# A change to a kernel

A Trainium2 kernel in Tile for eight cores. Each change is traced through the code before it is run; then its result is given, and at the end why.

## The inputs

From the reference program:

~~~python
D_MODEL = 1024
BATCH = 1
SEQ = 1024
DEPTH = 1
DEC_BATCH = 1
DEC_SEQ = 256
PAST_LEN = 128
F32 = jnp.float32
N_MIXERS = 4
EXPAND = 2
E_WIDTH = EXPAND * D_MODEL
NORM_EPS = 1e-6
CHUNK = 64
HG_DK = 128
HG_HEADS = E_WIDTH // HG_DK
HG_DV = E_WIDTH // HG_HEADS
HY_EMB = 33
HY_BANDS = (HY_EMB - 1) // 2
HY_FH = 64
HY_INNER = 2
HY_SHORT = 3
HY_FAST_DECAY = 0.3
HY_SLOW_DECAY = 1.5
HY_TARGET = 1e-2
HY_FILTER_SCALE = 0.05
RT_HEADS = 4
RT_QK = D_MODEL
RT_DK = RT_QK // RT_HEADS
RT_DV = E_WIDTH // RT_HEADS
RT_ROPE_BASE = 10000.0
LRU_CONV = 4
LRU_BLOCKS = 16
LRU_BS = E_WIDTH // LRU_BLOCKS
LRU_C = 8.0
N_HG = len(range(0, DEPTH, N_MIXERS))
N_HY = len(range(1, DEPTH, N_MIXERS))
N_RT = len(range(2, DEPTH, N_MIXERS))
N_LRU = len(range(3, DEPTH, N_MIXERS))
kernel_name = 'hybrid_bidir_interleaved_encoder'
~~~

The reference program's inputs, by name, type and shape, before any split over the cores:

~~~text
x_prompt: bfloat16 [1, 1024, 1024]
x_sample: bfloat16 [1, 256, 1024]
c_prompt: bfloat16 [1, 1024]
c_sample: bfloat16 [1, 1024]
ada_w: bfloat16 [1, 1024, 3072]
ada_b: bfloat16 [1, 3072]
norm_g: bfloat16 [1, 1024]
final_g: bfloat16 [1024]
hg_lb: bfloat16 [2, 2048]
hg_w_in: bfloat16 [1, 1024, 10240]
hg_norm_g: bfloat16 [1, 128]
hg_w_out: bfloat16 [1, 2048, 1024]
hy_w_in: bfloat16 [0, 1024, 8192]
hy_b_in: bfloat16 [0, 8192]
hy_conv_w: bfloat16 [0, 3, 6144]
hy_conv_b: bfloat16 [0, 6144]
hy_f_w1: bfloat16 [0, 33, 64]
hy_f_b1: bfloat16 [0, 64]
hy_f_w2: bfloat16 [0, 2, 64, 64]
hy_f_b2: bfloat16 [0, 2, 64]
hy_f_wout: bfloat16 [0, 64, 4096]
hy_f_freq: bfloat16 [0, 64]
hy_skip: bfloat16 [0, 2048]
hy_w_out: bfloat16 [0, 2048, 1024]
rt_w_in: bfloat16 [0, 1024, 6144]
rt_gn_g: bfloat16 [0, 2048]
rt_w_out: bfloat16 [0, 2048, 1024]
lru_w_in: bfloat16 [0, 1024, 4096]
lru_conv_w: bfloat16 [0, 4, 2048]
lru_conv_b: bfloat16 [0, 2048]
lru_gate_w: bfloat16 [0, 2, 2, 16, 128, 128]
lru_gate_b: bfloat16 [0, 2, 2, 2048]
lru_lambda: bfloat16 [0, 2, 2048]
lru_w_out: bfloat16 [0, 2048, 1024]
~~~

## The kernel

This version passes the check below. Parts that the changes do not touch are left out, as marked.

~~~python
from contextlib import ExitStack
import numpy as np
import ml_dtypes
# ... lines 4 to 9 stand in the diff
U16 = mybir.dt.uint16
ACT = mybir.ActivationFunctionType
ALU = mybir.AluOpType
ALL8 = ("core_a", "core_b", "hbm")
GROUPS = [list(range(8))]
D = 1024
NTOK = 1280
NBLK = 10
NCH = 20
KT = 8
QSCALE = 2.0 ** -6
ONESV = 2.0 ** 12 / 128.0
EPS = 1e-6
# ... lines 23 to 25 left out
SQ_ENG = "avavavavav"
SET_E = "natural_log_exp_and_others"
SET_S = "sigmoid_and_others"
# ... lines 29 to 34 left out
def weave(main, side, start=0, every=1):
    side = list(side)
    for i, m in enumerate(main):
        m()
        if i >= start:
            for _ in range(every):
                if side:
                    side.pop(0)()
    for s in side:
        s()
def kernel(tc: tile.TileContext, ins: dict, outs: list) -> None:
# ... lines 46 to 57 left out
    pid = nc.sync.partition_id()
    with ExitStack() as es:
        pool = lambda name, bufs, **kw: es.enter_context(tc.tile_pool(name=name, bufs=bufs, **kw))
        cst = pool("cst", 1)
        wk = pool("wk", 2)
        wp = pool("wp", 1)
        psA = pool("psA", 3, space=bass.MemoryType.PSUM)
# ... lines 65 to 71 stand in the diff
        ep = early_es.enter_context(tc.tile_pool(name="early", bufs=1))
        cT = cst.tile([128, 2, 8], BF16, name="cT")
        nc.sync.dma_start(out=cT[:, 0, :], in_=ins["c_prompt"][0, :].rearrange("(p k) -> p k", p=128))
        nc.sync.dma_start(out=cT[:, 1, :], in_=ins["c_sample"][0, :].rearrange("(p k) -> p k", p=128))
        adaw = ep.tile([128, 8, 384], BF16, name="adaw")
        nc.sync.dma_start(out=adaw[:], in_=ins["ada_w"][0].rearrange("(p k) c -> p k c", p=128))
        ident = cst.tile([128, 128], BF16, name="ident")
        nc.sync.dma_start(out=ident[:], in_=ident_d[:, :])
        vecs = cst.tile([128, 128], BF16, name="vecs")
# ... lines 81 to 85 left out
        xt = [ep.tile([128, D], BF16, name=f"x{b}") for b in range(NBLK)]
        wseg = {}
        def load_x(b0, b1):
            for b in range(b0, b1):
                src = xp[0, b * 128:(b + 1) * 128, :] if b < 8 else xs[0, (b - 8) * 128:(b - 7) * 128, :]
                nc.sync.dma_start(out=xt[b][:], in_=src)
# ... lines 92 to 106 left out
        mask = cst.tile([128, 2, 128], U16, name="mask")
# ... lines 108 to 114 left out
        epst = cst.tile([128, 1], F32, name="epst")
        nc.vector.memset(epst[:], EPS)
        ce = cst.tile([128, 16], F32, name="ce")
        nc.scalar.activation(ce[:], cT[:].rearrange("p a b -> p (a b)"), ACT.Exp, scale=-1.0)
        nc.vector.tensor_scalar(ce[:], ce[:], 1.0, None, ALU.add)
        nc.vector.reciprocal(ce[:], ce[:])
        cs = cst.tile([128, 2, 8], BF16, name="cs")
        nc.vector.tensor_tensor(cs[:].rearrange("p a b -> p (a b)"), ce[:], cT[:].rearrange("p a b -> p (a b)"), ALU.mult)
        aps = psS.tile([128, 8], F32, name="aps", tag="s")
# ... lines 124 to 127 left out
        vps = psS.tile([128, 128], BF16, name="vps", tag="s")
        nc.tensor.transpose(vps[:], vecs[:], ident[:])
        vv = cst.tile([128, 16], F32, name="vv")
        nc.vector.tensor_copy(vv[:], vps[:, 0:16])
        adam = cst.tile([128, 3, 2], F32, name="adam")
        nc.vector.tensor_tensor(adam[:], aps[:, 0:6].rearrange("p (a b) -> p a b", b=2),
                                vv[:, 8:11].unsqueeze(2).to_broadcast([128, 3, 2]), ALU.add)
        modr = cst.tile([128, 8, 6], F32, name="modr")
# ... lines 136 to 151 stand in the diff
        dgs = {}
        ss = cst.tile([128, NBLK], F32, name="ss")
        def square(b):
            junk = ep.tile([128, D], BF16, name="junk", tag="junk", bufs=3)
# ... lines 156 to 166 stand in the diff
                dgs[b] = dg
        xcnt = [0]
        def xT_group(gi, k, wide):
            t0, n = TGS[gi]
            nb = n // 128
            sq = 0 if gi < 3 else 1
            if wide:
                pp, tg = ps_rot[rot[xcnt[0] % 8]]
            else:
                pp, tg = ps_rot[(1, 1, 2, 2, 3)[xcnt[0] % 5]]
            ps = pp.tile([128, 512], F32, name="xps", tag=tg)
            xcnt[0] += 1
            for j in range(nb):
                nc.tensor.matmul(ps[:, 128 * j:128 * j + 128], lhsT=xt[t0 // 128 + j][:, 128 * k:128 * k + 128],
                                 rhs=dgs[t0 // 128 + j][:], start=True, stop=True)
            if k % 2 == 0:
                nc.scalar.activation(hT[gi][:, k, :], ps[:, 0:n], ACT.Identity, scale=amul[:, k, sq:sq + 1], bias=shf[:, k, sq:sq + 1])
            else:
                nc.vector.tensor_scalar(hT[gi][:, k, :], ps[:, 0:n], amul[:, k, sq:sq + 1], shf[:, k, sq:sq + 1], ALU.mult, ALU.add)
# ... lines 186 to 214 stand in the diff
            ps = psA.tile([128, 512], F32, name="ps", tag="a")
            for k in range(8):
                nc.tensor.matmul(ps[:, 0:n], lhsT=w[:, k, c0:c0 + 128], rhs=hT[gi][:, k, :], start=(k == 0), stop=(k == 7))
            return ps[:, 0:n]
        def p_f(h, d, gi):
            t0, n = TGS[gi]
            ps = proj_mm(wseg["ff" if d == 0 else "fb"], 128 * h, gi)
            nc.scalar.activation(sgs[h, d][:, t0:t0 + n], ps, ACT.Sigmoid)
        def proj_wide(w, c0, wi):
            ps = psA.tile([128, 512], F32, name="ps", tag="a")
            for gi in WGS[wi][2]:
                o0, n = TGS[gi][0] - WGS[wi][0], TGS[gi][1]
                for k in range(8):
                    nc.tensor.matmul(ps[:, o0:o0 + n], lhsT=w[:, k, c0:c0 + 128], rhs=hT[gi][:, k, :], start=(k == 0), stop=(k == 7))
            return ps[:, 0:WGS[wi][1]]
        qs = {}
        def p_q(h, wi):
            t0, n, _ = WGS[wi]
            if h not in qs:
                qs[h] = sgp.tile([128, NTOK], BF16, name="qs", tag="qs")
            ps = proj_wide(wseg["q"], 128 * h, wi)
            sg = wk.tile([128, 512], F32, name="sgt", tag="sgt")
            nc.scalar.activation(sg[:, 0:n], ps, ACT.Sigmoid)
            nc.vector.scalar_tensor_tensor(qs[h][:, t0:t0 + n], ps, QSCALE, sg[:, 0:n], ALU.mult, ALU.mult)
        zr = {}
# ... lines 240 to 246 stand in the diff
        def mk_kk(h, d):
# ... lines 248 to 253 stand in the diff
        p_f(1, 0, 0)
        for k in range(8):
            xT_group(1, k, False)
        p_f(0, 1, 0)
# ... lines 258 to 267 stand in the diff
              [P(xT_group, 3, k, False) for k in range(8)], 0, 3)
        for d in range(2):
            p_f(0, d, 3)
# ... lines 271 to 291 stand in the diff
            for bb in range(2):
                b = 2 * b2 + bb
                gi = TG_OF[b]
                tl = b * 128 - TGS[gi][0]
                for k in range(8):
                    nc.tensor.matmul(ps[:, 256 * bb:256 * bb + 256], lhsT=hT[gi][:, k, tl:tl + 128], rhs=wseg["v"][:, k, :],
                                     start=(k == 0), stop=(k == 7))
            nc.scalar.activation(vfull[:, 2 * b2:2 * b2 + 2, :].rearrange("p b c -> p (b c)"), ps[:], ACT.Copy)
        fl = lambda ap: ap.rearrange("p c j -> p (c j)")
        nat = lambda t: t[:].rearrange("p (c h j) -> p h c j", h=2, j=32)
        c64 = lambda t: t[:].rearrange("p (c j) -> p c j", j=64)
        b2c = lambda t: t[:].rearrange("p (b c j) -> p b c j", c=2, j=64)
        bc64 = lambda ap: ap.unsqueeze(2).to_broadcast([128, NBLK, 64])
# ... lines 305 to 311 stand in the diff
            lr = hd.tile([128, 2, NCH], F32, name="lr", tag="lr", bufs=2)
            lq = hd.tile([128, 3, NBLK], F32, name="lq", tag="lq", bufs=2)
            x1 = hd.tile([128, NBLK, 2], BF16, name="x1", tag="x1", bufs=2)
            x2 = hd.tile([128, NBLK, 2], BF16, name="x2", tag="x2", bufs=2)
            x3 = hd.tile([128, 2, NBLK], BF16, name="x3", tag="x3", bufs=2)
            ww = hd.tile([128, NBLK], F32, name="ww", tag=f"ww{d}", bufs=2)
            two = lambda ap: ap.rearrange("p (b c) -> p b c", c=2)
            ctx = {}
            def s1():
                if d == 0:
                    nc.scalar.activation(gI[:], sg3[:, :, 32:64], ACT.Ln, scale=sc, bias=bi)
                    nc.vector.tensor_tensor_scan(fl(dd[:, 1]), rmask[:], fl(gI[:]), 0.0, ALU.mult, ALU.add)
                else:
                    nc.scalar.activation(gI[:], sg3[:, :, 0:32], ACT.Ln, scale=sc, bias=bi)
                    nc.vector.tensor_tensor_scan(fl(dd[:, 0])[:, ::-1], rmask[:], fl(gI[:])[:, ::-1], 0.0, ALU.mult, ALU.add)
            def s2():
                if d == 0:
                    nc.scalar.activation(gX[0][:, :, 0:31], sg3[:, :, 1:32], ACT.Ln, scale=sc, bias=bi)
                    nc.scalar.activation(gE[:], sg3[:, :, 0], ACT.Ln, scale=sc, bias=bi)
# ... lines 331 to 346 left out
            def s3():
# ... lines 348 to 356 left out
                nc.vector.tensor_tensor(kt[:], kks[h, d][:], ei[:], ALU.mult)
                nc.vector.tensor_tensor(b2c(kb)[:, :, f], b2c(kt)[:, :, f], bc64(x3[:, 0, :]), ALU.mult)
                nc.vector.tensor_tensor(b2c(kb)[:, :, l], b2c(kt)[:, :, l], bc64(x1[:, :, l]), ALU.mult)
                nc.gpsimd.tensor_copy(nat(kx[d])[:, d], nat(kt)[:, d])
                nc.vector.tensor_tensor(khx[:], b2c(kt)[:, :, f], bc64(x1[:, :, f]), ALU.mult)
                res.update(kt=kt, kb=kb, khx=khx, ww=ww)
            def s4():
                ee = hd.tile([128, NTOK], BF16, name="ee", tag="ee")
                nc.scalar.activation(nat(ee), dd[:], ACT.Exp)
                qt = hd.tile([128, NTOK], BF16, name=f"qt{d}", tag=f"qt{d}")
                qb = hd.tile([128, NTOK], BF16, name=f"qb{d}", tag=f"qb{d}", bufs=2)
                qhx = hd.tile([128, NBLK, 64], BF16, name=f"qhx{d}", tag=f"qhx{d}")
                nc.vector.tensor_tensor(qt[:], qs[h][:], ee[:], ALU.mult)
                nc.gpsimd.tensor_tensor(qhx[:], b2c(qt)[:, :, l], bc64(x2[:, :, l]), ALU.mult)
                nc.gpsimd.tensor_tensor(b2c(qb)[:, :, f], b2c(qt)[:, :, f], bc64(x2[:, :, f]), ALU.mult)
                nc.gpsimd.tensor_tensor(b2c(qb)[:, :, l], b2c(qt)[:, :, l], bc64(x3[:, 1, :]), ALU.mult)
                res.update(qt=qt, qb=qb, qhx=qhx)
            return [s1, s2, s3, s4]
        BG = ((0, 4), (4, 4), (8, 2))
        def att_kT(h, g):
            steps = []
            for d in range(2):
                kT = hd.tile([128, NBLK, 128], BF16, name=f"kT{d}", tag=f"kT{d}")
                g[d]["kT"] = kT
                for b0, nb in ((8, 2), (0, 4), (4, 4)) if d == 0 else ((8, 2), (4, 4), (0, 4)):
                    def f(d=d, b0=b0, nb=nb, kT=kT):
                        tp = psS.tile([128, 512], BF16, name="tp", tag="s")
                        for j in range(nb):
                            nc.tensor.transpose(tp[:, 128 * j:128 * j + 128], g[d]["kb"][:, 128 * (b0 + j):128 * (b0 + j) + 128], ident[:])
                        nc.scalar.activation(kT[:, b0:b0 + nb, :].rearrange("p b c -> p (b c)"), tp[:, 0:128 * nb], ACT.Copy)
                    steps.append(f)
            return steps
        def att_state(h, g):
            Sp = [hd.tile([128, NBLK, 128], BF16, name=f"Sp{d}", tag=f"Sp{d}") for d in range(2)]
            for d in range(2):
                g[d]["Sp"] = Sp[d]
            steps = []
            for bls in (((8, 0, 1, 2), (9, 7, 6, 5)), ((3, 4, 5, 6), (4, 3, 2, 1))):
                def fn(bls=bls):
                    us = []
                    for d in range(2):
                        ups = psU.tile([128, 4, 128], F32, name="ups", tag="u")
                        for jj, b in enumerate(bls[d]):
                            nc.tensor.matmul(ups[:, jj], lhsT=g[d]["kT"][:, b, :], rhs=vfull[:, b, 128 * h:128 * h + 128], start=True, stop=True)
                        us.append(ups)
                    for i in range(4):
                        for d in range(2):
                            b = bls[d][i]
                            U = us[d][:, i, :]
                            if b in ((0, 8) if d == 0 else (7, 9)):
                                nc.vector.tensor_copy(Sp[d][:, b, :], U)
                            else:
                                prv = b - 1 if d == 0 else b + 1
                                nc.vector.scalar_tensor_tensor(Sp[d][:, b, :], Sp[d][:, prv, :], g[d]["ww"][:, b:b + 1], U, ALU.mult, ALU.add)
                steps.append(fn)
            return steps
# ... lines 413 to 420 stand in the diff
                        for j in range(nb):
                            b = b0 + j
                            spb = sp[:, 128 * j:128 * j + 128]
                            for keys, hf in ((g[d]["kt"], 1 - d), (kx[d], d)):
                                for c in range(2):
                                    cs_ = slice(128 * b + 64 * c, 128 * b + 64 * c + 64)
                                    hs = slice(128 * b + 64 * c + 32 * hf, 128 * b + 64 * c + 32 * hf + 32)
                                    nc.tensor.matmul(spb[64 * c:64 * c + 64, 64 * c + 32 * hf:64 * c + 32 * hf + 32],
                                                     lhsT=keys[:, cs_], rhs=g[d]["qt"][:, hs], start=True, stop=True, skip_group_check=True)
                            sl_ = slice(128 * b + 64 * l, 128 * b + 64 * l + 64)
                            sf_ = slice(128 * b + 64 * f, 128 * b + 64 * f + 64)
                            cr = [(f, l, g[d]["khx"][:, b, :], g[d]["qhx"][:, b, :]),
                                  (l, f, g[d]["kb"][:, sl_], g[d]["qb"][:, sf_])]
# ... lines 434 to 450 stand in the diff
                    for j in range(nb):
# ... lines 452 to 458 stand in the diff
                                mms.append((128 * j, 128, g[d]["Sp"][:, prv, :], g[d]["qb"][:, 128 * b:128 * b + 128]))
                        for i, (o0, w, l, r) in enumerate(mms):
                            nc.tensor.matmul(ops[:, o0:o0 + w], lhsT=l, rhs=r, start=(i == 0), stop=(i == len(mms) - 1), skip_group_check=True)
                    o2 = wk.tile([128, 512], BF16, name="o2", tag="o2")
                    nc.scalar.activation(o2[:, 0:n], ops[:, 0:n], ACT.Square)
                    st.update(ops=ops, o2=o2)
                def fn_(b0=b0, nb=nb, n=n, st=st):
                    ms = psS.tile([128, 512], F32, name="ms", tag="s")
                    nc.tensor.matmul(ms[:, 0:n], lhsT=ones[:], rhs=st["o2"][:, 0:n], start=True, stop=True)
                    lnm = wk.tile([128, 512], F32, name="lnm", tag="sgt")
                    nc.scalar.activation(lnm[:, 0:n], ms[:, 0:n], ACT.Ln, bias=epst[:])
                    rs = wk.tile([128, 512], BF16, name="rs", tag="rs")
                    nc.scalar.activation(rs[:, 0:n], lnm[:, 0:n], ACT.Exp, scale=-0.5)
                    t = 128 if b0 < 8 else 32
                    v3 = lambda ap: ap.rearrange("p (s t) -> p s t", t=t)
                    if zg is None:
                        nc.vector.tensor_tensor(og_view(h, b0, nb), v3(st["ops"][:, 0:n]), v3(rs[:, 0:n]), ALU.mult)
                    else:
                        nc.vector.tensor_tensor(og_view(h, b0, nb), v3(st["oz"][:, 0:n]), v3(rs[:, 0:n]), ALU.mult)
                def fz_(b0=b0, n=n, st=st):
                    oz = wk.tile([128, 512], BF16, name="oz", tag="oz")
                    nc.vector.tensor_tensor(oz[:, 0:n], st["ops"][:, 0:n], zg()[:, 128 * b0:128 * b0 + n], ALU.mult)
                    st.update(oz=oz)
                steps.append((fo_, fn_, fz_ if zg is not None else (lambda: None)))
            return steps
        nc.scalar.preload_act_table_set(SET_E)
        gA, gB = [{}, {}], [{}, {}]
        g0, g1 = gating(0, 0, gA[0]), gating(0, 1, gA[1])
        g0[0]()
        g0[1]()
        p_z(0, 0)
# ... lines 490 to 503 stand in the diff
            zs = hd.tile([128, NTOK], BF16, name="zs", tag="zs")
            nc.scalar.activation(zs[:], zr[h][:], ACT.Sigmoid)
            zg = hd.tile([128, NTOK], BF16, name=f"zg{h}")
            nc.vector.scalar_tensor_tensor(zg[:], zr[h][:], ngs[:], zs[:], ALU.mult, ALU.mult)
# ... lines 508 to 524 stand in the diff
        g1[0]()
        g1[1]()
        p_v(1)
        p_v(2)
        g0[2]()
        p_v(3)
# ... lines 531 to 551 stand in the diff
        wo1 = []
        for i, tg in enumerate(("ff", "fb", "q", "v")):
            w = wp.tile([128, 2, D], BF16, name=f"wo1_{i}", tag=f"w_{tg}")
# ... lines 555 to 578 stand in the diff
                for hf in range(2):
                    yp[hf] = psA.tile([128, 512], F32, name="ps", tag="a")
            for hf in range(2):
                nc.tensor.matmul(yp[hf][:], lhsT=rc[h][:, R, 0:128], rhs=wsel(h, R)[:, 512 * hf:512 * hf + 512],
                                 start=(h == 0 and R == 0), stop=(h == 1 and R == 7))
        def op_sample(h):
            if "s" not in yp:
                yp["s"] = psA.tile([128, 512], F32, name="ps", tag="a")
            for R in range(8):
# ... lines 588 to 608 stand in the diff
        tile_mesh_alltoall_device(tc, rc[1][:], og[1][:], replica_groups=GROUPS)
        main_es.close()
        lt = es.enter_context(tc.tile_pool(name="late", bufs=1, reuse_waits="tile"))
        xown = lt.tile([128, D], BF16, name="xown")
        nc.sync.dma_start(out=xown[:], in_=xp[0][bass.ds(pid * 128, 128), :])
        xsown = lt.tile([128, 256], BF16, name="xsown")
        fing = lt.tile([128, D], BF16, name="fing")
        nc.sync.dma_start(out=fing[:], in_=ins["final_g"][:].partition_broadcast(128))
        fings = lt.tile([128, 256], BF16, name="fings")
        for j in range(4):
# ... lines 619 to 651 stand in the diff
~~~

## The check

Each version is built for the chip and then run in the instruction-level simulator with its race detector on. The run must end, and the outputs must be finite and agree with the reference within bounds. A version can fail by a data race, a semaphore race, a deadlock, NaN or inf, wrong values, a read of memory that it has not written, or a refusal by the build. The simulator fills memory that was never written with NaN and refuses most reads of bytes that still belong to an earlier tile. Tile gives a tile its slot at its first write; tiles of one tag take their slots in the order in which the code first writes them, while other ready work may be reordered; a deadlock over slots is found when the kernel is built. The race detector takes semaphore waits and drains, with what follows from them, as order. Queue order serves between TensorE's matmuls and transposes, except in the row-tile case below; on another engine it does not order a compute instruction's write after an earlier compute instruction's read, whatever the distance. It also counts as data races, when nothing orders them, two engines on one PSUM bank and 32-partition quadrant, reads included; two matmuls from different row tiles of one tiling mode into one bank and quadrant; and two Pool instructions in which different Q7 cores both read or both write the same 16 partitions, the cores being counted from each operand's start partition. A wait on an engine's compute instruction covers its earlier compute instructions. Most reads of SBUF or PSUM bytes last written under another tensor's name are refused, padding included.

## Change 1, to the kernel above

~~~diff
--- before.py
+++ after.py
@@ -4,6 +4,7 @@
 import concourse.bass as bass
 import concourse.tile as tile
 from concourse import mybir
+from concourse.libnrt import TRN2_NUM_CORES_PER_NODE, ArmIdentity, PhysicalAddress, get_dma_mask_from_physical
 from concourse.kernels.custom_comms.mesh import tile_mesh_allgather_device, tile_mesh_alltoall_device
 F32 = mybir.dt.float32
 BF16 = mybir.dt.bfloat16
@@ -65,7 +66,7 @@
         psS = pool("psS", 2, space=bass.MemoryType.PSUM)
         psU = pool("psU", 2, space=bass.MemoryType.PSUM)
         psO = pool("psO", 1, space=bass.MemoryType.PSUM)
-        es.enter_context(tc.manual_schedule(engines={mybir.EngineType.PE, mybir.EngineType.Activation}))
+        es.enter_context(tc.manual_schedule(engines={mybir.EngineType.PE, mybir.EngineType.Activation, mybir.EngineType.DVE}))
         nc.scalar.preload_act_table_set(SET_E)
         sgp = pool("sgp", 1)
         early_es = ExitStack()
@@ -136,16 +137,30 @@
         tile_mesh_allgather_device(tc, modr[:], adam[:].rearrange("p a b -> p (a b)"), "R p f -> S p R f", replica_groups=GROUPS)
         mod = modr[:].rearrange("p r (j s) -> p (r j) s", s=2)
         amul = cst.tile([128, 8, 2], F32, name="amul")
-        nc.vector.scalar_tensor_tensor(amul[:], mod[:, 8:16, :], 1.0, vv[:, 0:8].unsqueeze(2).to_broadcast([128, 8, 2]),
-                                       ALU.add, ALU.mult)
         shf = cst.tile([128, 8, 2], F32, name="shf")
-        nc.vector.tensor_copy(shf[:], mod[:, 0:8, :])
-        l0, l1 = vv[:, 11:13], vv[:, 13:15]
+        def modulation():
+            nc.vector.scalar_tensor_tensor(amul[:], mod[:, 8:16, :], 1.0, vv[:, 0:8].unsqueeze(2).to_broadcast([128, 8, 2]),
+                                           ALU.add, ALU.mult)
+            nc.vector.tensor_copy(shf[:], mod[:, 0:8, :])
         lbt = cst.tile([128, 4, 2], F32, name="lbt")
+        lb = cst.tile([128, 2], F32, name="lb")
+        oml = cst.tile([128, 2], F32, name="oml")
+        noml = cst.tile([128, 2], F32, name="noml")
+        ngs = cst.tile([128, 1], F32, name="ngs")
         mx, e0, e1, sm = (lbt[:, i, :] for i in range(4))
-        nc.vector.tensor_tensor(mx, l0, l1, ALU.max)
-        nc.vector.tensor_tensor(e0, l0, mx, ALU.subtract)
-        nc.vector.tensor_tensor(e1, l1, mx, ALU.subtract)
+        def lower_bound_exp():
+            l0, l1 = vv[:, 11:13], vv[:, 13:15]
+            nc.vector.tensor_tensor(mx, l0, l1, ALU.max)
+            nc.vector.tensor_tensor(e0, l0, mx, ALU.subtract)
+            nc.vector.tensor_tensor(e1, l1, mx, ALU.subtract)
+            nc.scalar.activation(lbt[:, 1:3, :], lbt[:, 1:3, :], ACT.Exp)
+        def lower_bound():
+            nc.vector.tensor_tensor(sm, e0, e1, ALU.add)
+            nc.vector.reciprocal(sm, sm)
+            nc.vector.tensor_tensor(lb[:], e0, sm, ALU.mult)
+            nc.vector.tensor_tensor(oml[:], e1, sm, ALU.mult)
+            nc.vector.tensor_scalar(noml[:], oml[:], -1.0, None, ALU.mult)
+            nc.vector.tensor_scalar(ngs[:], vv[:, 15:16], 1.0 / QSCALE, None, ALU.mult)
         ps_rot = [(psA, "a"), (psS, "s"), (psU, "u"), (psO, "o")]
         rot = [0, 0, 0, 1, 1, 2, 2, 3]
         hT = [cst.tile([128, 8, n], BF16, name=f"hT{gi}") for gi, (t0, n) in enumerate(TGS)]
@@ -156,11 +171,18 @@
             if SQ_ENG[b] == "a":
                 nc.scalar.activation(junk[:], xt[b][:], ACT.Square, accum_out=ss[:, b:b + 1])
             else:
-                nc.vector.scalar_tensor_tensor(junk[:], xt[b][:], 1.0, xt[b][:], ALU.mult, ALU.mult, accum_out=ss[:, b:b + 1])
-        def rstd(b0, b1):
+                eng = nc.vector if SQ_ENG[b] == "v" else nc.gpsimd
+                eng.scalar_tensor_tensor(junk[:], xt[b][:], 1.0, xt[b][:], ALU.mult, ALU.mult, accum_out=ss[:, b:b + 1])
+        mhalf = cst.tile([128, 8], F32, name="mhalf")
+        nc.gpsimd.memset(mhalf[:], -0.5)
+        def rstd(b0, b1, on_pool=False):
             r = ss[:, b0:b1]
-            nc.scalar.activation(r, r, ACT.Ln, scale=1.0 / D, bias=epst[:])
-            nc.scalar.activation(r, r, ACT.Exp, scale=-0.5)
+            if on_pool:
+                nc.gpsimd.tensor_scalar(r, r, 1.0 / D, EPS, ALU.mult, ALU.add)
+                nc.gpsimd.tensor_tensor(r, r, mhalf[:, 0:b1 - b0], ALU.pow)
+            else:
+                nc.scalar.activation(r, r, ACT.Ln, scale=1.0 / D, bias=epst[:])
+                nc.scalar.activation(r, r, ACT.Exp, scale=-0.5)
             for b in range(b0, b1):
                 dg = ep.tile([128, 128], BF16, name="dg", tag="dg", bufs=10)
                 nc.vector.tensor_scalar(dg[:], ident[:], ss[:, b:b + 1], None, ALU.mult)
@@ -186,29 +208,19 @@
         square(0)
         square(1)
         rstd(0, 2)
+        lower_bound_exp()
+        modulation()
+        for k in range(8):
+            xT_group(0, k, True)
         square(2)
         square(3)
         rstd(2, 4)
-        nc.scalar.activation(lbt[:, 1:3, :], lbt[:, 1:3, :], ACT.Exp)
-        nc.vector.tensor_tensor(sm, e0, e1, ALU.add)
-        nc.vector.reciprocal(sm, sm)
-        lb = cst.tile([128, 2], F32, name="lb")
-        oml = cst.tile([128, 2], F32, name="oml")
-        noml = cst.tile([128, 2], F32, name="noml")
-        nc.vector.tensor_tensor(lb[:], e0, sm, ALU.mult)
-        nc.vector.tensor_tensor(oml[:], e1, sm, ALU.mult)
-        nc.vector.tensor_scalar(noml[:], oml[:], -1.0, None, ALU.mult)
-        ngs = cst.tile([128, 1], F32, name="ngs")
-        nc.vector.tensor_scalar(ngs[:], vv[:, 15:16], 1.0 / QSCALE, None, ALU.mult)
-        for k in range(8):
-            xT_group(0, k, True)
+        lower_bound()
         ones = cst.tile([128, 128], BF16, name="ones")
-        nc.vector.memset(ones[:], ONESV)
-        ones1 = cst.tile([128, 128], BF16, name="ones1")
-        nc.vector.memset(ones1[:], 1.0)
+        nc.gpsimd.memset(ones[:], ONESV)
         rmask = cst.tile([128, 640], BF16, name="rmask")
-        nc.vector.memset(rmask[:], 1.0)
-        nc.vector.memset(rmask[:].rearrange("p (c j) -> p c j", j=32)[:, :, 0:1], 0.0)
+        nc.gpsimd.memset(rmask[:], 1.0)
+        nc.gpsimd.memset(rmask[:].rearrange("p (c j) -> p c j", j=32)[:, :, 0:1], 0.0)
         sgs = {(h, d): sgp.tile([128, NTOK], F32, name=f"sg{h}{d}", tag=f"sg{h}{d}") for h in range(2) for d in range(2)}
         def proj_mm(w, c0, gi):
             n = TGS[gi][1]
@@ -240,7 +252,7 @@
         def p_z(h, wi):
             t0, n, _ = WGS[wi]
             if h not in zr:
-                zr[h] = zp.tile([128, NTOK], F32, name=f"zr{h}")
+                zr[h] = sgp.tile([128, NTOK], F32, name=f"zr{h}", tag=f"sg0{h}")
             ps = proj_wide(wseg["z"], 128 * h, wi)
             nc.scalar.activation(zr[h][:, t0:t0 + n], ps, ACT.Copy)
         kks = {}
@@ -248,6 +260,21 @@
             kk = sgp.tile([128, NTOK], BF16, name=f"kk{d}", tag=f"kk{d}")
             nc.scalar.activation(kk[:], sgs[h, d][:], ACT.Identity, scale=noml[:, h:h + 1], bias=oml[:, h:h + 1])
             kks[h, d] = kk
+        gb = cst.tile([128, D], BF16, name="gb")
+        gbs = cst.tile([128, 256], BF16, name="gbs")
+        gate16 = cst.tile([128, 2, 8], BF16, name="gate16")
+        gT = cst.tile([16, 128], BF16, name="gT")
+        gdram = nc.dram_tensor("gate_rows", [2, 8, 128], BF16, kind="Internal")
+        def gate_rows():
+            nc.vector.tensor_copy(gate16[:], mod[:, 16:24, :].rearrange("p k s -> p s k"))
+            gps = psS.tile([16, 128], BF16, name="gps", tag="s")
+            nc.tensor.transpose(gps[:], gate16[:].rearrange("p s k -> p (s k)"), ident[:])
+            nc.vector.tensor_copy(gT[:], gps[:])
+            nc.sync.dma_start(out=gdram[:, :, :].rearrange("s k p -> (s k) p"), in_=gT[:])
+            nc.sync.dma_start(out=gb[:], in_=gdram[0, :, :].rearrange("k p -> (k p)").partition_broadcast(128))
+            for j in range(4):
+                nc.sync.dma_start(out=gbs[32 * j:32 * j + 32, :],
+                                  in_=gdram[1, 2 * j:2 * j + 2, :].rearrange("k p -> (k p)").partition_broadcast(32))
         nc.scalar.preload_act_table_set(SET_S)
         P = lambda fn, *a: (lambda: fn(*a))
         p_f(0, 0, 0)
@@ -258,10 +285,8 @@
         p_f(1, 1, 0)
         for b in range(4, 10):
             square(b)
-        nc.scalar.preload_act_table_set(SET_E)
-        rstd(4, 8)
-        rstd(8, 10)
-        nc.scalar.preload_act_table_set(SET_S)
+        rstd(4, 8, True)
+        rstd(8, 10, True)
         weave([P(p_f, 0, 0, 1), P(p_f, 1, 0, 1), P(p_f, 0, 1, 1), P(p_f, 1, 1, 1)],
               [P(xT_group, 2, k, False) for k in range(8)], 0, 2)
         weave([P(p_f, 0, 0, 2), P(p_f, 0, 1, 2), P(p_q, 0, 0)],
@@ -271,21 +296,22 @@
             mk_kk(0, d)
         p_q(0, 1)
         p_q(0, 2)
+        gate_rows()
         early_es.close()
         main_es = ExitStack()
-        zp = main_es.enter_context(tc.tile_pool(name="zp", bufs=1, reuse_waits="tile"))
         hd = main_es.enter_context(tc.tile_pool(name="hd", bufs=1, reuse_waits="tile"))
         vfull = hd.tile([128, NBLK, 256], BF16, name="vfull")
-        Pb, kx, gX = [], [], []
+        Pb, kx, gX = [[], []], [], []
         for d in range(2):
-            p = hd.tile([128, NBLK, 128], BF16, name=f"P{d}")
-            nc.gpsimd.memset(p[:], 0.0)
-            Pb.append(p)
+            for h in range(2):
+                p = hd.tile([128, NBLK, 128], BF16, name=f"P{h}{d}")
+                nc.gpsimd.memset(p[:], 0.0)
+                Pb[h].append(p)
             p = hd.tile([128, NTOK], BF16, name=f"kx{d}")
             nc.gpsimd.memset(p[:], 0.0)
             kx.append(p)
             p = hd.tile([128, NCH, 32], F32, name=f"gX{d}")
-            nc.vector.memset(p[:, :, 31:32] if d == 0 else p[:, :, 0:1], 0.0)
+            nc.gpsimd.memset(p[:, :, 31:32] if d == 0 else p[:, :, 0:1], 0.0)
             gX.append(p)
         def p_v(b2):
             ps = psA.tile([128, 512], F32, name="ps", tag="a")
@@ -305,7 +331,7 @@
         def gating(h, d, res):
             sg3 = c64(sgs[h, d])
             sc, bi = oml[:, h:h + 1], lb[:, h:h + 1]
-            gI = hd.tile([128, NCH, 32], F32, name="gI", tag="gI")
+            gI = hd.tile([128, NCH, 32], F32, name="gI", tag="gI", bufs=2)
             gE = hd.tile([128, NCH], F32, name="gE", tag="gE", bufs=2)
             dd = hd.tile([128, 2, NCH, 32], F32, name="dd", tag="dd", bufs=2)
             f, l = d, 1 - d
@@ -413,8 +439,8 @@
         half = lambda ap, hf: ap.rearrange("p (c h j) -> p h c j", h=2, j=32)[:, hf]
         def att_scores(h, g):
             steps = []
-            for b0, nb in ((8, 2), (0, 4), (4, 4)):
-                for d in range(2):
+            for d in range(2):
+                for b0, nb in ((8, 2), (0, 4), (4, 4)):
                     def f(b0=b0, nb=nb, d=d):
                         f, l = d, 1 - d
                         sp = psS.tile([128, 512], F32, name="sps", tag="s")
@@ -434,17 +460,17 @@
                             for (rc_, cc_, lh, rh) in (cr if f == 0 else cr[::-1]):
                                 nc.tensor.matmul(spb[64 * rc_:64 * rc_ + 64, 64 * cc_:64 * cc_ + 64], lhsT=lh, rhs=rh,
                                                  start=True, stop=True, skip_group_check=True)
-                        nc.vector.copy_predicated(Pb[d][:, b0:b0 + nb, :], mask[:, d, :].unsqueeze(1).to_broadcast([128, nb, 128]), sp[:, 0:128 * nb].rearrange("p (b c) -> p b c", c=128))
+                        nc.vector.copy_predicated(Pb[h][d][:, b0:b0 + nb, :], mask[:, d, :].unsqueeze(1).to_broadcast([128, nb, 128]), sp[:, 0:128 * nb].rearrange("p (b c) -> p b c", c=128))
                     steps.append(f)
             return steps
         og = [cst.tile([128, 8, 160], BF16, name=f"og{h}") for h in range(2)]
         def og_view(h, b0, nb):
             return og[h][:, b0:b0 + nb, 0:128] if b0 < 8 else og[h][:, :, 128:160]
-        def att_out(h, g, zg):
+        def att_out(h, g, zg, banks):
             steps = []
             for i, (b0, nb) in enumerate(((8, 2), (0, 4), (4, 4))):
                 n = 128 * nb
-                pp, tg = ((psO, "o"), (psU, "u"), (psU, "u"))[i]
+                pp, tg = banks[i]
                 st = {}
                 def fo_(b0=b0, nb=nb, n=n, pp=pp, tg=tg, st=st):
                     ops = pp.tile([128, 512], F32, name="ops", tag=tg)
@@ -452,7 +478,7 @@
                         b = b0 + j
                         mms = []
                         for d in range(2):
-                            mms.append((128 * j, 128, vfull[:, b, 128 * h:128 * h + 128], Pb[d][:, b, :]))
+                            mms.append((128 * j, 128, vfull[:, b, 128 * h:128 * h + 128], Pb[h][d][:, b, :]))
                         for d in range(2):
                             if b not in ((0, 8) if d == 0 else (7, 9)):
                                 prv = b - 1 if d == 0 else b + 1
@@ -490,14 +516,14 @@
         g1[0]()
         g1[1]()
         p_z(0, 1)
+        p_z(0, 2)
         g0[2]()
-        p_z(0, 2)
+        p_z(1, 0)
         g0[3]()
-        p_z(1, 0)
+        p_z(1, 1)
         g1[2]()
-        p_z(1, 1)
+        p_z(1, 2)
         g1[3]()
-        p_z(1, 2)
         nc.scalar.preload_act_table_set(SET_S)
         zgs = {}
         def z_gate(h):
@@ -508,17 +534,33 @@
             zgs[h] = zg
         kTA, scA = att_kT(0, gA), att_scores(0, gA)
         p_f(1, 0, 2)
+        kTA[0]()
+        kTA[1]()
+        kTA[2]()
         p_f(1, 0, 3)
         mk_kk(1, 0)
         p_f(1, 1, 2)
+        scA[0]()
+        scA[1]()
+        scA[2]()
         p_f(1, 1, 3)
         mk_kk(1, 1)
-        weave([P(p_q, 1, wi) for wi in range(3)], kTA + scA, 0, 3)
+        kTA[3]()
+        kTA[4]()
+        kTA[5]()
+        p_q(1, 0)
+        scA[3]()
+        scA[4]()
+        scA[5]()
         z_gate(0)
+        p_q(1, 1)
+        p_q(1, 2)
         z_gate(1)
         nc.scalar.preload_act_table_set(SET_E)
-        stA, outA = att_state(0, gA), att_out(0, gA, lambda: zgs[0])
+        stA = att_state(0, gA)
+        outA = att_out(0, gA, lambda: zgs[0], ((psO, "o"), (psA, "a"), (psA, "a")))
         g0, g1 = gating(1, 0, gB[0]), gating(1, 1, gB[1])
+        kTB, scB = att_kT(1, gB), att_scores(1, gB)
         g0[0]()
         g0[1]()
         p_v(0)
@@ -531,21 +573,25 @@
         g0[3]()
         p_v(4)
         stA[0]()
+        kTB[0]()
+        kTB[1]()
+        kTB[2]()
+        stA[1]()
         g1[2]()
-        stA[1]()
-        g1[3]()
+        for f_ in scB[0:3]:
+            f_()
         outA[0][0]()
         outA[0][2]()
-        kTB = att_kT(1, gB)
-        kTB[0]()
         outA[1][0]()
         outA[1][2]()
+        g1[3]()
         outA[0][1]()
-        kTB[1]()
         outA[2][0]()
         outA[2][2]()
         outA[1][1]()
-        kTB[2]()
+        kTB[3]()
+        kTB[4]()
+        kTB[5]()
         outA[2][1]()
         rc = [cst.tile([128, 8, 160], BF16, name=f"rc{h}") for h in range(2)]
         tile_mesh_alltoall_device(tc, rc[0][:], og[0][:], replica_groups=GROUPS)
@@ -555,24 +601,6 @@
             nc.sync.dma_start(out=w[:], in_=wo_v[:, 1, 2 * i:2 * i + 2, :])
             wo1.append(w)
         wsel = lambda h, R: wo0[:, R, :] if h == 0 else wo1[R // 2][:, R % 2, :]
-        gb = cst.tile([128, D], BF16, name="gb")
-        gbs = cst.tile([128, 256], BF16, name="gbs")
-        def gate_rows():
-            for hf in range(2):
-                gps = psA.tile([128, 512], F32, name="ps", tag="a")
-                for j in range(4):
-                    kq = 4 * hf + j
-                    dg = wk.tile([128, 128], BF16, name="dgg", tag="dgg")
-                    nc.vector.tensor_scalar(dg[:], ident[:], mod[:, 16 + kq, 0:1], None, ALU.mult)
-                    nc.tensor.matmul(gps[:, 128 * j:128 * j + 128], lhsT=ones1[:], rhs=dg[:], start=True, stop=True)
-                nc.scalar.activation(gb[:, 512 * hf:512 * hf + 512], gps[:], ACT.Copy)
-            gps = psA.tile([128, 512], F32, name="ps", tag="a")
-            for kq in range(8):
-                dg = wk.tile([128, 128], BF16, name="dgg", tag="dgg")
-                nc.vector.tensor_scalar(dg[:], ident[:], mod[:, 16 + kq, 1:2], None, ALU.mult)
-                j = kq // 2
-                nc.tensor.matmul(gps[32 * j:32 * j + 32, 128 * (kq % 2):128 * (kq % 2) + 128], lhsT=ones1[:, 0:32], rhs=dg[:], start=True, stop=True)
-            nc.scalar.activation(gbs[:], gps[:, 0:256], ACT.Copy)
         yp = {}
         def op_prompt(h, R):
             if not yp:
@@ -588,21 +616,17 @@
                 for j in range(4):
                     nc.tensor.matmul(yp["s"][32 * j:32 * j + 32, 0:256], lhsT=rc[h][:, R, 128:160], rhs=wsel(h, R)[:, 256 * j:256 * j + 256],
                                      start=(h == 0 and R == 0), stop=(h == 1 and R == 7), skip_group_check=True)
-        stB, scB, outB = att_state(1, gB), att_scores(1, gB), att_out(1, gB, lambda: zgs[1])
-        for st_ in kTB[3:]:
-            st_()
+        stB = att_state(1, gB)
+        outB = att_out(1, gB, lambda: zgs[1], ((psO, "o"), (psU, "u"), (psU, "u")))
         fill = [P(op_prompt, 0, R) for R in range(8)] + [P(op_sample, 0)]
         def fpop(n):
             for _ in range(n):
                 if fill:
                     fill.pop(0)()
         stB[0]()
-        scB[0]()
-        scB[1]()
+        for f_ in scB[3:6]:
+            f_()
         stB[1]()
-        for st_ in scB[2:]:
-            st_()
-        gate_rows()
         o0, o1, o2_ = outB
         o0[0](); o0[2](); o1[0](); o1[2](); o0[1](); o2_[0](); o2_[2](); fpop(2); o1[1](); fpop(2); o2_[1]()
         fpop(9)
@@ -619,33 +643,57 @@
             nc.sync.dma_start(out=xsown[32 * j:32 * j + 32, :], in_=xs[0][bass.ds(pid * 32, 32), 256 * j:256 * j + 256])
             nc.sync.dma_start(out=fings[32 * j:32 * j + 32, :],
                               in_=ins["final_g"][256 * j:256 * j + 256].partition_broadcast(32))
+        yr = lt.tile([128, 1280], F32, name="yr")
+        fo = lt.tile([128, 1280], BF16, name="fo")
+        fss = lt.tile([128, 4], F32, name="fss")
+        every = lt.tile([128, 7, 1280], BF16, name="every")
+        nc.gpsimd.memset(every[:], 0.0)
+        junk = lt.tile([128, D], BF16, name="junk")
+        yf = lt.tile([128, 1280], F32, name="yf")
         op_sample(1)
-        for R in range(8):
+        cs_ = slice(1024, 1280)
+        nc.vector.tensor_tensor(yr[:, cs_], yp["s"][:, 0:256], gbs[:], ALU.mult)
+        nc.vector.tensor_tensor(yr[:, cs_], yr[:, cs_], xsown[:], ALU.add)
+        nc.scalar.activation(junk[:, 0:256], yr[:, cs_], ACT.Square, accum_out=fss[:, 2:3])
+        nc.vector.tensor_tensor(yf[:, cs_], yr[:, cs_], fings[:], ALU.mult)
+        for R in range(4):
             op_prompt(1, R)
-        fo = lt.tile([128, 1280], BF16, name="fo")
-        yr = lt.tile([128, 1280], F32, name="yr")
-        fss = lt.tile([128, 4], F32, name="fss")
-        nc.vector.tensor_tensor(yr[:, 1024:1280], yp["s"][:, 0:256], gbs[:], ALU.mult)
-        nc.vector.tensor_tensor(yr[:, 1024:1280], yr[:, 1024:1280], xsown[:], ALU.add)
-        junk = lt.tile([128, D], BF16, name="junk", tag="junk", bufs=2)
-        nc.scalar.activation(junk[:, 0:256], yr[:, 1024:1280], ACT.Square, accum_out=fss[:, 2:3])
         sps = psS.tile([128, 512], F32, name="sps", tag="s")
         nc.tensor.matmul(sps[:, 0:1], lhsT=sel[:], rhs=fss[:, 2:3], start=True, stop=True)
-        for half in range(2):
-            sl = slice(512 * half, 512 * half + 512)
-            nc.vector.tensor_tensor(yr[:, sl], yp[half][:], gb[:, sl], ALU.mult)
+        for R in range(4, 8):
+            op_prompt(1, R)
+        nc.scalar.activation(fss[:, 3:4], sps[:, 0:1], ACT.Ln, scale=1.0 / D, bias=epst[:])
+        nc.scalar.activation(fss[:, 3:4], fss[:, 3:4], ACT.Exp, scale=-0.5)
+        nc.vector.tensor_scalar(fo[:, cs_], yf[:, cs_], fss[:, 3:4], None, ALU.mult)
+        for hf in range(2):
+            sl = slice(512 * hf, 512 * hf + 512)
+            nc.vector.tensor_tensor(yr[:, sl], yp[hf][:], gb[:, sl], ALU.mult)
             nc.vector.tensor_tensor(yr[:, sl], yr[:, sl], xown[:, sl], ALU.add)
-            junk = lt.tile([128, D], BF16, name="junk", tag="junk", bufs=2)
-            nc.scalar.activation(junk[:, 0:512], yr[:, sl], ACT.Square, accum_out=fss[:, half:half + 1])
+            nc.scalar.activation(junk[:, sl], yr[:, sl], ACT.Square, accum_out=fss[:, hf:hf + 1])
+        nc.vector.tensor_tensor(yf[:, 0:512], yr[:, 0:512], fing[:, 0:512], ALU.mult)
         nc.vector.tensor_tensor(fss[:, 0:1], fss[:, 0:1], fss[:, 1:2], ALU.add)
-        nc.vector.tensor_copy(fss[:, 1:2], sps[:, 0:1])
-        nc.scalar.activation(fss[:, 0:2], fss[:, 0:2], ACT.Ln, scale=1.0 / D, bias=epst[:])
-        nc.scalar.activation(fss[:, 0:2], fss[:, 0:2], ACT.Exp, scale=-0.5)
-        nc.vector.scalar_tensor_tensor(fo[:, 0:1024], yr[:, 0:1024], fss[:, 0:1], fing[:], ALU.mult, ALU.mult)
-        nc.vector.scalar_tensor_tensor(fo[:, 1024:1280], yr[:, 1024:1280], fss[:, 1:2], fings[:], ALU.mult, ALU.mult)
-        every = lt.tile([128, 8, 1280], BF16, name="every")
-        tile_mesh_allgather_device(tc, every[:], fo[:], "R p f -> S p R f", replica_groups=GROUPS)
-        nc.sync.dma_start(out=outs[0][0].rearrange("(r t) d -> t r d", t=128), in_=every[:, :, 0:1024])
+        nc.scalar.activation(fss[:, 0:1], fss[:, 0:1], ACT.Ln, scale=1.0 / D, bias=epst[:])
+        nc.scalar.activation(fss[:, 0:1], fss[:, 0:1], ACT.Exp, scale=-0.5)
+        nc.scalar.activation(fo[:, 0:512], yf[:, 0:512], ACT.Copy, scale=fss[:, 0:1])
+        nc.vector.scalar_tensor_tensor(fo[:, 512:1024], yr[:, 512:1024], fss[:, 0:1], fing[:, 512:1024], ALU.mult, ALU.mult)
+        with tc.collective(replica_groups=GROUPS, shared_outs=[every[:]], sems=1) as cc:
+            (recv,) = cc.sems
+            for arm in tc.SwitchCoreId([mybir.EngineType.Pool], n=TRN2_NUM_CORES_PER_NODE):
+                rank = arm.logical % 8
+                root = arm.logical - rank
+                phys = {ArmIdentity(k, n=128).logical: k for k in range(128)}
+                mask_of = lambda r: get_dma_mask_from_physical(phys[root + r], phys[root])
+                if rank == 0:
+                    cc.wait_inc(recv, sum(mask_of(r).bit_count() for r in range(1, 8)), acquire=[every[:]])
+                else:
+                    to = PhysicalAddress.from_phys(phys[root], node_id=arm.node_id_4)
+                    cc.remote_dma(every[:, rank - 1, :], fo[:], remote_sem=recv, pid=to.pnc, routing_id=to.rid,
+                                  dma_engine_mask=mask_of(rank))
+        op_, os_ = outs[0][0], outs[1][0]
+        nc.sync.dma_start(out=op_[0:128, :], in_=fo[:, 0:1024])
         for j in range(4):
-            nc.sync.dma_start(out=outs[1][0][:, 256 * j:256 * j + 256].rearrange("(r t) d -> t r d", t=32),
-                              in_=every[32 * j:32 * j + 32, :, 1024:1280])
+            nc.sync.dma_start(out=os_[0:32, 256 * j:256 * j + 256], in_=fo[32 * j:32 * j + 32, cs_])
+        nc.sync.dma_start(out=op_[128:1024, :].rearrange("(r t) d -> t r d", t=128), in_=every[:, :, 0:1024])
+        for j in range(4):
+            nc.sync.dma_start(out=os_[32:256, 256 * j:256 * j + 256].rearrange("(r t) d -> t r d", t=32),
+                              in_=every[32 * j:32 * j + 32, :, cs_])
~~~

### Trace

1. The diff, hunk by hunk.
 - The import adds libnrt names.
 - `manual_schedule` gains DVE.
 - `modulation`, `lower_bound_exp` and `lower_bound` become functions over `amul`, `shf`, `lbt`, `lb`, `oml`, `noml`, `ngs`.
 - `square` gets a Pool branch. `rstd` gets a Pool path with `mhalf`.
 - `xT_group(0, ...)` moves before `square(2)`, `ones1` goes, and `ones` and `rmask` are set by Pool.
 - `zr` moves from pool `zp` to `sgp`, tags `sg00`/`sg01`.
 - `gate_rows` becomes a PE transpose plus a trip through DRAM `gate_rows`.
 - `Pb` doubles to one set per head, `gI` gets two slots, and `gX` edges are set by Pool.
 - `att_scores` loops d outermost. `att_out` takes `banks`.
 - `p_z`, `kTA`, `scA`, `stA`, `kTB`, `scB` are reordered.
 - The tail has a new order, a 7-row `every`, a hand-written collective, and split output DMAs.

2. What does the schedule hunk imply? PE, ACT and DVE now all issue in code order. A tile whose tag has one slot takes that slot at its first write, after all accesses of the previous tile. If one of those accesses comes later in the code, on an engine that cannot reach it, the build finds a cycle. This is the test for every moved call below.

3. Modulation: `lower_bound_exp` reads `vv`, written by the copy from `vps`; its Exp runs while SET_E is loaded. `modulation` waits on `modr`, whose gather needs `adam`, an earlier DVE write. `lower_bound` reads `e0`, `e1` after the Exp, and `mk_kk` uses `oml`/`noml` later. The order closes.

4. `rstd(4, 8, True)`: is the value the same? `tensor_scalar` gives r/D + EPS, and `pow` with -0.5 from `mhalf[:, 0:4]` gives the inverse root; for (8, 10) it takes two columns. All operands are in SBUF, so Pool's lack of PSUM access does not matter. The Skill does not say whether Pool takes `pow`. `SQ_ENG` holds only a and v, so the new Pool branch of `square` never runs.

5. `zr[0]` in tag `sg00`: who still reads `sgs[0,0]` when `p_z(0, 0)` writes? `mk_kk(0, 0)` and `g0[0]`, `g0[1]` read it, and both stand before `p_z(0, 0)`. `zr[1]` takes `sg01`; `p_z(1, 0)` follows `g1[0]` and `g1[1]`. The printed part of `s3` reads `kks`, not `sg3`; part of it is left out. On the printed lines this holds.

6. `gate_rows`: `gate16` [128, 2, 8] is transposed to 16 rows s*8+k by 128 columns, copied to `gT`, and stored to `gdram`. `gb` column k*128+p then holds the same value as the old diagonal matmul gave. For j = 0, 1, 3, `gbs` rows 32j take k = 2j, 2j+1, channels 256j onward, as before. The store and the loads of `gdram` are DMAs, and the Trainium skill's DMA page says one queue does not order them, so a semaphore wait is required. Whether the builder records a dependency on a raw DRAM tensor is not printed. This stays an open risk.

7. Attention for head 0: `kTA[0..2]` fill `kT0`, `kTA[3..5]` fill `kT1`; each `tp` (tag `s`, two slots in `psS`) is emptied by the ACT copy in the same step. `scA[0..2]` are d = 0 and `scA[3..5]` d = 1, each emptied by `copy_predicated` into `Pb[0][d]`. Pool had set those tiles to zero. This much is sound.

8. Now the head 1 order: `stA[0]()`, `kTB[0]()`, `kTB[1]()`, `kTB[2]()`, `stA[1]()`. Does `kTB` overwrite something that `stA[1]` still needs? `kT = hd.tile([128, NBLK, 128], BF16, name=f"kT{d}", tag=f"kT{d}")` passes no `bufs`, and `hd` is opened with `bufs=1`. Head 0 and head 1 therefore share one slot for `kT0`.
 - `stA[0]` runs `bls` = ((8,0,1,2), (9,7,6,5)), so on d = 0 it reads head 0's `kT0` blocks 8, 0, 1, 2.
 - `stA[1]` runs ((3,4,5,6), (4,3,2,1)), so it reads blocks 3, 4, 5, 6 of that same tile through `lhsT=g[d]["kT"][:, b, :]`.
 - Here g is `gA`, so the tile meant is head 0's, not the new one.
 Head 0's `kT0` is thus released only after the matmuls of `stA[1]`.

9. The three steps by hand.
 - `kTB[0]`: PE transposes blocks 8, 9 into `tp` slot A; the ACT copy is the first write of head 1's `kT0` and waits for the release by `stA[1]`.
 - `kTB[1]`: PE transposes blocks 0 to 3 into slot B; its ACT copy queues behind the first.
 - `kTB[2]`: PE needs a third `tp`; `psS` has two slots, and slot A is free only after the ACT copy of `kTB[0]`.
 - `stA[1]`: its matmuls stand after `kTB[2]`'s transposes on PE, which is in manual order.
 So PE at `kTB[2]` waits on ACT's first copy, that copy waits on PE's `stA[1]`, and that waits behind `kTB[2]`. The cycle is closed.

10. Could another rule break it? PE cannot pass `stA[1]` ahead, since its order is the code's. ACT cannot skip the copy either. The earlier version called `kTB[0]` after `stA[1]`, so the release always came first. No extra slot for `kT` or `tp` appears in the diff.

11. The remaining slots. `kTB[3..5]` write `kT1` after `stA[1]`. `Sp` for head 1 is first written in `stB[0]`, after all of `outA`. `outA` takes `o`, `a`, `a`, and each `ops` is released at its `fz_`. `oz` and `o2` have two slots, and the third writer follows `outA[0][1]`. No second cycle shows here.

12. Tail: `every` has rows 0 to 6 for ranks 1 to 7, and `wait_inc` sums the engine masks of those seven senders. Rank 0 writes `op_[0:128]` from `fo` and the rest from `every`. Other ranks write zeros there, which matters only if the check compares every core's output. The Pool memset of `every` must precede arrivals; `shared_outs` names it, but the ready signal is not printed. Space: `yf` adds 5120 bytes, `every` gives back 2560 and `junk` 2048, so growth is small.

13. Weighing: the slot cycle of step 9 is certain on every schedule and is met when the kernel is built, before any data race over `gdram` or value on another core could show. The forecast is a deadlock over the single `kT0` slot and the two `psS` slots.

Verdict before the run: it deadlocks (chance of passing: 4 in 100).

### Result

The version deadlocked.

~~~text
concourse.bass_interp.DeadlockException: Deadlock detected!
Tile kT0_1107 (needed by I-1265, InstActivation from kernel.py::412) is waiting for a slot of tag 'kT0' (without tag= or offset=, a tile's tag is its name) of pool 'hd' (bufs=1); all of that tag's slots are held by kT0_823.
Tile tp_1272 (needed by I-1273, InstMatmult from kernel.py::411) is waiting for a slot of tag 's' of pool 'psS' (bufs=2); all of that tag's slots are held by tp_1262, tp_1266.
If the tiles on a line above must be live at the same time, raise bufs= for their tag or give some of them another tag.
Core 0, ins I-1271, InstActivation from kernel.py::412 deadlocked waiting for instruction I-1265, InstActivation from kernel.py::412 to start in instruction I-1271
Core 0, ins I-1274, InstMatmult from kernel.py::411 deadlocked waiting for instruction I-1273, InstMatmult from kernel.py::411 to start in instruction I-1274
Core 0, ins I-1275, InstMatmult from kernel.py::411 deadlocked waiting for instruction I-1274, InstMatmult from kernel.py::411 to start in instruction I-1275
Core 0, ins I-1277, InstActivation from kernel.py::412 deadlocked waiting for instruction I-1273, InstMatmult from kernel.py::411 to complete in instruction I-1277
Core 0, ins I-1277, InstActivation from kernel.py::412 deadlocked waiting for instruction I-1275, InstMatmult from kernel.py::411 to complete in instruction I-1277
Core 0, ins I-1277, InstActivation from kernel.py::412 deadlocked waiting for instruction I-1274, InstMatmult 
~~~

## Trying a fix

Step 9 found this fault. kT0_1107 is head 1's tile and kT0_823 head 0's, still owed to `stA[1]`; tp_1272 is the third `tp`, of `kTB[2]`, blocked by tp_1262 and tp_1266. Calling `stA[1]()` before `kTB[0]()` supplies the release without more space.

~~~diff
--- before.py
+++ after.py
@@ -574,8 +574,8 @@
         p_v(4)
         stA[0]()
+        stA[1]()
         kTB[0]()
         kTB[1]()
         kTB[2]()
-        stA[1]()
         g1[2]()
         for f_ in scB[0:3]:
~~~

Head 0's last reads of `kT0` now precede the first write of head 1's, so ACT can empty each `tp`. The two `ups` of `stA[1]` wait only for DVE reads in `stA[0]`, which come earlier. No byte is added. The later slots appear to close, but the deadlock hid the `gdram` round trip, Pool's `pow` and the root-only gather, whose other cores output zeros. Passing is somewhat more likely than not. Chance of passing: 66 in 100.

The patched version was refused by the build.

~~~text
ValueError: After the barrier signal I-1816 (kernel.py:679), a core can reach the end of the program without waiting for the barrier (by arm 4 of any switch_core_id). On that path, issue one of the tc.collective's transfers or signals, or call its wait_entry_barrier.
~~~

### A second try, on top of the first

The run shows the first fault gone: the slot deadlock is absent, and a second fault that it hid now shows. The build says that after barrier signal I-1816 (kernel.py:679) a core can end by arm 4 without waiting for the barrier. Line 679 likely belongs to the collective of change 1. Its arms split at `if rank == 0:`. The others issue `cc.remote_dma`, a transfer, which meets the demand. The rank 0 arm has only `cc.wait_inc`, which declares a gain and by default executes nothing, so it issues neither transfer nor signal. Arm 4 is therefore likely one whose `arm.logical % 8` is 0. The repair must supply a barrier wait on that path. A transfer from the root would add needless counts; `cc.wait_entry_barrier` keeps the seven-sender gather, with `every[:]`, the one shared buffer, likely what `synchronizes` must name.

~~~diff
--- before.py
+++ after.py
@@ -685,4 +685,5 @@
                 mask_of = lambda r: get_dma_mask_from_physical(phys[root + r], phys[root])
                 if rank == 0:
+                    cc.wait_entry_barrier(synchronizes=[every[:]])
                     cc.wait_inc(recv, sum(mask_of(r).bit_count() for r in range(1, 8)), acquire=[every[:]])
                 else:
~~~

Every arm now waits for the barrier: seven ranks before their transfer, the root by the added call. The count on `recv` and the space stay as they were. The form of `synchronizes` is a guess from `shared_outs` and `acquire`, and the call sits inside an arm. Behind it remain the order of the `gdram` store and loads, Pool's `pow`, and the zeros that seven cores write if every core's output is compared. The odds are about even. Chance of passing: 52 in 100.

The patched version passed the check.

The run confirms both repairs together: the slot cycle is gone and the build accepts the root's path (not run on a chip). It cures both faults and gives up only the placing of three `kTB` steps between the two `stA` calls. It bears out the guessed `synchronizes=[every[:]]`. No other printed place needs mending.

## Why change 1 failed

Two rules decide. A tag with one slot frees it only after the last reader of its previous tile, and manual engines keep code order; both come from the code and the first message. Before the change `kTB[0]` stood after both `stA` calls, which protected it.

The second rule comes from the build's refusal: once a core has signalled the entry barrier, each path to the program's end must wait for it, by a transfer or signal of the collective or by an explicit wait. An announced count is not such a wait. The kernel before the change had no hand-written collective here; it called `tile_mesh_allgather_device`.

On a chip. The build stops while the instructions are being ordered, so no program exists and nothing reaches a chip.

The trace in hindsight. Steps 8 and 9 decided the first fault, and they hold.

The second fault lay in step 12, which counted the seven senders rightly but left the ready signal open and did not ask what the root itself issues. The build refused that path until the patched version waited for the barrier there. Step 13 foresaw only the slot cycle.

Step 12's zeros stand: each core zeroes its own `every` with `nc.gpsimd.memset(every[:], 0.0)`, and the sends go only to rank 0's. The check passes with them. Step 6 leaves out j = 2, for which the same holds.

The doubts over `gdram` in step 6 and over Pool's `pow` in step 4 close for the check, since the patched version keeps both. Step 5 rested partly on left-out lines.

To carry over. When the first write of a tile needs a slot of its tag that an earlier tile still holds, and that write is moved ahead of the earlier tile's last reader, check whether the reader's engine, if its order is manual, must first pass an instruction that waits for the writer. In a hand-written collective, check also that each path to the program's end waits for the entry barrier, above all the path through an arm that only receives.
